# A change to a kernel

A Trainium2 kernel in raw Bass. Each change is traced through the code before it is run; then its result is given, and at the end why.

## The inputs

From the reference program:

~~~python
D_MODEL = 1024
BATCH = 1
SEQ = 512
DEPTH = 2
GROUP_WIDTH = D_MODEL // 4
HEAD_DIM = 64
N_HEADS_A = GROUP_WIDTH // HEAD_DIM
DIFF_DH = HEAD_DIM // 2
N_HEADS_B = GROUP_WIDTH // HEAD_DIM
CONV_CH = GROUP_WIDTH
CONV_GROUPS = 4
CONV_K = 31
N_HEADS_D = GROUP_WIDTH // HEAD_DIM
DILATED_CFG = ((128, 1), (512, 4), (2048, 16))
GRID_W = 64
NA_KH_MAX = 8
NA_KW = 16
ROPE_THETA = 10000.0
Q_BLOCK = 128
N_GROUPS = 4
EXPERTS_PER_GROUP = 8
N_EXPERTS = N_GROUPS * EXPERTS_PER_GROUP
TOP_K_INNER = 2
D_EXPERT = D_MODEL // 2
MOE_BLOCK = 256
EPS = 1e-6
NEG_INF = -1e30
W_A = 3 * N_HEADS_A * HEAD_DIM
W_B = 3 * N_HEADS_B * HEAD_DIM
W_C = 2 * CONV_CH
W_D = 3 * N_HEADS_D * HEAD_DIM
P_IN = W_A + W_B + W_C + W_D
kernel_name = "hybrid_parallel_mixer_hmoe_block"
F32 = jnp.float32
_drawn_inputs = setup_inputs
def setup_inputs(seed: int = 0) -> dict:
    key = jax.random.key(seed)
    ks = jax.random.split(key, 24)
    L, D = DEPTH, D_MODEL
    nrm = lambda k, shp, sc: jax.random.normal(k, shp, F32) * sc
    return {
        "x": nrm(ks[0], (BATCH, SEQ, D), 1.0),
        "c": nrm(ks[1], (BATCH, D), 1.0),
        "w_ada": nrm(ks[2], (L, D, 6 * D), 0.5 * D ** -0.5),
        "b_ada": nrm(ks[3], (L, 6 * D), 0.01),
        "g_norm1": 1.0 + nrm(ks[4], (L, D), 0.05),
        "g_norm2": 1.0 + nrm(ks[5], (L, D), 0.05),
        "w_in": nrm(ks[6], (L, D, P_IN), D ** -0.5),
        "diff_lambda": nrm(ks[7], (L, 4, DIFF_DH), 0.1),
        "diff_subln": 1.0 + nrm(ks[8], (L, 2 * DIFF_DH), 0.05),
        "na_rpb": nrm(ks[9], (L, N_HEADS_B, 2 * NA_KH_MAX - 1, 2 * NA_KW - 1), 0.05),
        "conv_dw": nrm(ks[10], (L, CONV_K, CONV_CH), CONV_K ** -0.5),
        "conv_b": nrm(ks[11], (L, CONV_CH), 0.01),
        "conv_norm_g": 1.0 + nrm(ks[12], (L, CONV_CH), 0.05),
        "conv_norm_b": nrm(ks[13], (L, CONV_CH), 0.01),
        "w_out": nrm(ks[14], (L, D, D), D ** -0.5),
        "w_router_group": nrm(ks[15], (L, D, N_GROUPS), D ** -0.5),
        "w_router_expert": nrm(ks[16], (L, N_GROUPS, D, EXPERTS_PER_GROUP), D ** -0.5),
        "w_exp_gate": nrm(ks[17], (L, N_EXPERTS, D, D_EXPERT), D ** -0.5),
        "w_exp_up": nrm(ks[18], (L, N_EXPERTS, D, D_EXPERT), D ** -0.5),
        "w_exp_down": nrm(ks[19], (L, N_EXPERTS, D_EXPERT, D), D_EXPERT ** -0.5),
        "g_final": 1.0 + nrm(ks[20], (D,), 0.05),
    }
def setup_inputs(seed=0):
    import zlib
    import numpy as np
    out = dict(_drawn_inputs(seed))
    spreads = {}
    factors = {'b_ada': 3.309,
     'g_norm1': 3.564,
     'diff_lambda': 6.464,
     'diff_subln': 4.313,
     'na_rpb': 8.0,
     'conv_b': 8.0,
     'conv_norm_g': 5.059,
     'conv_norm_b': 24.344}
    for name, (base, spread) in spreads.items():
        noise = np.random.default_rng([zlib.crc32(name.encode()), seed]).standard_normal(out[name].shape)
        drawn = base * np.exp(spread * noise) if base else spread * noise
        out[name] = jnp.asarray(drawn.astype(out[name].dtype))
    for name, factor in factors.items():
        out[name] = (out[name] * factor).astype(out[name].dtype)
    return out
~~~

## The kernel

This version passes the check below. Parts that the changes do not touch are left out, as marked.

~~~python
import itertools
from contextlib import ExitStack
import concourse.bass as bass
from concourse import mybir
ALU = mybir.AluOpType
ACT = mybir.ActivationFunctionType
AX_X = mybir.AxisListType.X
F32 = mybir.dt.float32
I32 = mybir.dt.int32
U32 = mybir.dt.uint32
P = 128
D, S, DEPTH = 1024, 512, 2
TT = S // P
KD = D // P
NMOD = 6
GW = D // 4
HD = 64
# ... lines 18 to 24 left out
NG, EPG = 4, 8
NE = NG * EPG
# ... lines 27 to 34 left out
SLOTS = 6
# ... lines 36 to 43 left out
CONSTS = {"ident": 128, "before": 128, "groupmean": 128, "ones": 1, "iota": P, "ids": 2 * TT, "bit": NE, "first": NG,
# ... lines 45 to 49 left out
NCONST = _n
# ... lines 51 to 81 left out
ADA_NEXT = [[(l + 1, u) for u in range(NORM1_UNITS) if l + 1 < DEPTH] for l in range(DEPTH)]
# ... lines 83 to 98 left out
NBUF = SLOTS + 4
NEXP = 3 * NE
TURN = NBUF
# ... lines 102 to 105 left out
    ring, experts, last = [], [], None
# ... lines 107 to 122 left out
    return next(at[unit] for at in RING if unit in at)
# ... lines 124 to 140 left out
def plan_banks():
    used, at = [0] * 8, {}
# ... lines 143 to 150 left out
        assert key not in at
        at[key] = (b, used[b])
# ... lines 153 to 220 left out
def program(nc, a):
    bank_of = plan_banks()
    ctx = ExitStack()
    with ctx:
        def sb(name, shape, dt=F32):
            return ctx.enter_context(nc.sbuf_tensor(name, shape, dt))
        def sem(name):
            return ctx.enter_context(nc.semaphore(name))
        def dram(name, shape, dt=F32):
            return nc.dram_tensor(name, shape, dt, kind="Internal").ap()
        xn2_d = [dram(f"xn2_d{l}", (S, D)) for l in range(DEPTH)]
        yexp_d = [dram(f"yexp_d{l}", (2 * S, D)) for l in range(DEPTH)]
        ps = ctx.enter_context(nc.psum_tensor("ps", [P, 8, 512], F32))
# ... lines 234 to 236 left out
        x = sb("x", [P, TT, D])
        gate = sb("gate", [P, 2, D])
        hT = sb("hT", [P, KD, S])
        yT = hT
        arena = sb("arena", [P, 9216])
# ... lines 242 to 248 stand in the diff
        hid = arena[:, 5632:5632 + DE]
        hidT = arena[:, 6144:6144 + DE].rearrange("p (c s) -> p c s", c=KE)
        sqA = v["A"].rearrange("p t c -> p (t c)").rearrange("p (f s) -> p f s", f=2)
        late_probs = v["D"].rearrange("p t c -> p (t c)").rearrange("p (f s) -> p f s", f=2)
        masks = sb("masks", [P, 2, S])
        bias_t = [qkT[g].rearrange("p f s -> p (f s)") for g in "DA"]
        probs = work[:, 0:NPROB * S].rearrange("p (i s) -> p i s", i=NPROB)
# ... lines 256 to 268 left out
        C = {k: cst[:, C_AT[k]:C_AT[k] + w] for k, w in CONSTS.items()}
# ... lines 270 to 283 left out
        rstd = sb("rstd", [P, TT])
# ... lines 285 to 297 left out
        rt = z[:, 0, 200:280]
# ... lines 299 to 302 left out
        hots = hots5[:, 0:TT * NE].rearrange("p (t e) -> p t e", t=TT)
        sums = prob[3][:, 0:TT * NE + NE].rearrange("p (t e) -> p t e", t=TT + 1)
        rkc = prob[1][:, 256:256 + TT * NE + NE]
        rk = rkc[:, 0:TT * NE].rearrange("p (t e) -> p t e", t=TT)
        hotr = prob[2][:, 0:2 * TT * NE].rearrange("p (k t e) -> p k t e", k=2, t=TT)
        over = sb("over", [P, DEPTH], I32)
# ... lines 309 to 315 stand in the diff
        pieces = [[(0, arena[:, 6656:8704])], [(2048, arena[:, 8704:9216]), (2560, masks[:, 1, :]), (3072, gate[:, 0, :])]]
        weight_rows = [[place[:, 512 * i:512 * i + 512] for i in range(KD)] for place in places] \
            + [[piece[:, i:i + 512] for part in pieces for at, piece in part for i in range(0, piece.shape[1], 512)]]
        gfin = [(0, cst[:, C_AT["cosA"]:C_AT["cosA"] + 768]), (768, rT[:, :, :].rearrange("p i q -> p (i q)"))]
        dil = masks[:, :, :].rearrange("p a s -> p (a s)")[:, 0:2 * S - P]
        list_parts = prob[3][:, 0:P]
        lst = masks[:, 0, 0:P].bitcast(I32)
        gidx = masks[:, 0, P:2 * P].bitcast(I32)
        empty = masks[:, 0, 2 * P:3 * P]
        gcolumn = sb("gcolumn", [P, 1], I32)
        scolumn = sb("scolumn", [P, 1], I32)
        slot_in = [sem(f"slot_in{s}") for s in range(SLOTS)]
        half_in = [[sem(f"place{i}_half{h}_in") for i in range(NBUF)] for h in range(2)]
        gate_up_half, down_half = sem("gate_up_half_used"), sem("down_half_used")
        filled = [sem(f"bank_filled{b}") for b in range(8)]
# ... lines 331 to 335 left out
        dve_chain, pool_chain = sem("dve_chain"), sem("pool_chain")
# ... lines 337 to 357 left out
        mixed, mixed_last = sem("mixed"), sem("mixed_last")
        router_ready = sem("router_ready")
        xn_out = sem("xn_out")
# ... lines 361 to 368 stand in the diff
        over_ready = sem("over_ready")
        over_w = [sem(f"over_weights{l}") for l in range(DEPTH)]
        over_xg = [sem(f"over_tokens{l}") for l in range(DEPTH)]
# ... lines 372 to 380 left out
        def bank(key):
            return ps[:, bank_of[key][0], :]
        def bank4(key):
            return bank(key).rearrange("p (a s) -> p a s", a=4)
        def fills(ins, key):
            ins.then_inc(filled[bank_of[key][0]], 1)
        def drains(ins, key):
            ins.then_inc(drained[bank_of[key][0]], 1)
        def await_filled(eng, key):
            eng.wait_ge(filled[bank_of[key][0]], bank_of[key][1] + 1)
        def await_drained(eng, key):
            eng.wait_ge(drained[bank_of[key][0]], bank_of[key][1] + 1)
        def await_free(eng, key):
            if bank_of[key][1]:
                eng.wait_ge(drained[bank_of[key][0]], bank_of[key][1])
# ... lines 396 to 411 left out
        def await_unit_probs(eng, l, u):
            if u < 2:
                await_filled(eng, (l, "qkT", "B", TT - 1))
            elif u == FIRST_U["A"] + 2:
                await_filled(eng, (l, "o", PAIR_OF[LAST_U["D"]]))
# ... lines 417 to 429 left out
        def by_width(eng, words, it, j, body):
            with eng.If(((words[j] >> it) & 1) > 0):
                body(P)
            with eng.Else():
                body(HALF)
# ... lines 435 to 441 left out
            n -= NPROB
            if n >= 0:
                await_filled(eng, (l, "qkT", GROUPS[n // TT], n % TT))
# ... lines 445 to 451 stand in the diff
                key = (l, "logits" if t < TT - 1 else "last_logits")
                if t in (0, TT - 1):
                    await_filled(dve, key)
                ins = dve.scalar_tensor_tensor(lg[:, t, :], bank(key)[:, NLOG * t:NLOG * t + NLOG], rstd[:, t:t + 1], shift_row,
                                               ALU.mult, ALU.add)
# ... lines 457 to 461 left out
            def r3(first, n=NG):
                return rt[:, first:first + TT * n].rearrange("p (t n) -> p t n", t=TT)
            def spread(first, n):
                return view(z, 200 + first, [[W, P], [1, TT], [0, n]])
            diff, dv, gmax, pgrp = 0, 16, 20, 24
            eq, vmax, hotg, e01 = 28, 44, 48, 64
            link(dve.tensor_reduce(rt[:, gmax:gmax + TT], gl, AX_X, ALU.max))
            dve.tensor_tensor(r3(diff), gl, spread(gmax, NG), ALU.subtract).then_inc(rin_ready, 1)
# ... lines 470 to 485 left out
            dve.tensor_tensor(rt[:, dv:dv + TT], top8[:, :, 1], top8[:, :, 0], ALU.subtract).then_inc(rin_ready, 1)
            e2 = rt[:, e01:e01 + 2 * TT].rearrange("p (k t) -> p k t", k=2)
            found = rt[:, eq:eq + 2 * TT].rearrange("p (k t) -> p k t", k=2)
# ... lines 489 to 491 left out
            iota = view(cst, C_AT["iota"], [[NCONST, P], [0, TT], [1, NE]])
# ... lines 493 to 497 left out
            for t in range(1, TT):
                ins = dve.tensor_tensor(sums[:, t + 1, :], sums[:, t, :], hots[:, t, :], ALU.add)
# ... lines 500 to 502 left out
            dve.tensor_tensor(slot_val[:, :, 0:NE], hot.rearrange("p k t e -> p (k t) e"),
                              view(cst, C_AT["ids"], [[NCONST, P], [1, 2 * TT], [0, NE]]), ALU.mult)
            key = (l, "rank")
# ... lines 506 to 511 stand in the diff
            rank, blk, beq = z[:, 0, 340:348], z[:, 0, 348:356], z[:, 0, 356:356 + 2 * TT * NBLK]
            link(dve.tensor_reduce(rank, hotr.rearrange("p k t e -> p (k t) e"), AX_X, ALU.add))
            def slot_of_rank():
                return dve.tensor_tensor(slot_hot, view(cst, C_AT["iota"], [[NCONST, P], [0, 2 * TT], [1, P]]),
                                         view(z, 340, [[W, P], [1, 2 * TT], [0, P]]), ALU.is_equal)
            if ADA_NEXT[l]:
                await_filled(dve, (l + 1, "mods", 0))
            slot_of_rank().then_inc(slots_ready, 1)
# ... lines 520 to 524 left out
            link(dve.tensor_reduce(widef[:, NE:NE + 2], widef[:, 0:NE].rearrange("p (i j) -> p j i", j=2), AX_X, ALU.add))
            link(dve.tensor_copy(wide[l][:, :], widef[:, NE:NE + 2]))
            link(dve.tensor_reduce(rt[:, 40:41], rkc[:, TT * NE:], AX_X, ALU.max))
            dve.tensor_scalar(over[:, l:l + 1], rt[:, 40:41], CAP + 0.5, None, ALU.is_ge).then_inc(over_ready, 1)
            link(dve.tensor_scalar(blk, rank, float(CAP), None, ALU.is_ge))
            for b in range(2, NBLK):
                link(dve.scalar_tensor_tensor(blk, rank, float(CAP * b), blk, ALU.is_ge, ALU.add))
# ... lines 532 to 537 stand in the diff
            def slot_lists(key, c0, c1):
                await_filled(dve, key)
                lists = bank(key)[:, c0:c1]
# ... lines 541 to 578 stand in the diff
                dve.wait_ge(filled[4], at(4, e) + 1)
                if not isinstance(e, int) or e >= 1:
                    dve.wait_ge(filled[1], at(1, e))
                for q in range(4):
                    k = 4 + q
                    last = dve.tensor_scalar(xgT[:, k, :], ps[:, 4, P * q:P * q + P], modc[:, 3, k:k + 1],
                                             modc[:, 2, k:k + 1], ALU.mult, ALU.add)
                last.then_inc(drained[4], 1)
            def expert_hidden(e, it, j):
                def body(w):
                    dve.wait_ge(filled[1], at(1, e) + 1)
                    dve.wait_ge(drained[0], at(0, e) + 1)
                    if not isinstance(e, int) or e >= 1:
                        dve.wait_ge(filled[2], at(2, e))
                    dve.tensor_tensor(hid[0:w, :], ps[P - w:P, 1, :], sil[0:w, :], ALU.mult).then_inc(drained[1], 1)
                by_width(dve, words, it, j, body)
            def expert_rows(e, it, j):
                def body(w):
                    dve.wait_ge(filled[5], at(5, e) + 1)
                    if not isinstance(it, int) or it >= 1 or l:
                        dve.wait_ge(yrow_out[j], 16 * it + 16 * l * HE)
                    dve.tensor_tensor(yexp[j][0:w, 0:512], ps[0:w, 5, :], gate[0:w, 1, 0:512], ALU.mult).then_inc(drained[5], 1)
# ... lines 601 to 621 stand in the diff
            expert_hidden(NE - 1, HE - 1, 1)
            expert_rows(NE - 2, HE - 1, 0)
            expert_rows(NE - 1, HE - 1, 1)
            with on_overflow(dve, l):
                with dve.Fori(0, NE * (NBLK - 1)) as n:
# ... lines 627 to 633 left out
                    dve.tensor_tensor(hid, ps[:, 1, :], sil, ALU.mult).then_inc(over_dve[l], 1)
                    dve.wait_ge(over_pe[l], 4 * n + 4)
                    dve.tensor_tensor(yexp[0], ps[:, 5:7, :].rearrange("p b n -> p (b n)"), gate[:, 1, :], ALU.mult).then_inc(over_dve[l], 1)
        block = ctx.enter_context(nc.Block())
        @block.sync
        def _(sp):
            def await_expert_used(lo, e, c):
                b = (0, 1, 6)[c]
                sp.wait_ge(filled[b], expert_bank(lo, b) + e + 1)
            def await_ring_read(l, old):
                kind, m, u = ORDER[old]
                if kind == "ada" and (m, u) in ADA_NEXT[l]:
                    sp.wait_ge(next_ready, ADA_NEXT[l].index((m, u)) + 1)
                else:
                    await_filled(sp, last_use(old))
            def load(unit, dst, src):
# ... lines 650 to 655 left out
                sp.dma_start(dst, src).then_inc(slot_in[ring_slot(unit)], 16)
# ... lines 657 to 659 left out
            sp.dma_start(ca[:, :], a["c"].rearrange("b (p k) -> (b p) k", k=KD)).then_inc(consts_in, 16)
            sp.dma_start(cst[:, :], a["consts"]).then_inc(consts_in, 16)
            for u in range(NORM1_UNITS):
                load_ada(0, u)
                if u == 1:
                    sp.dma_start(x[:, :, :], a["x"].rearrange("b (t p) d -> p (b t) d", p=P)).then_inc(x_in, 16)
            def load_rows(l):
                with on_overflow(sp, l):
                    sp.wait_ge(over_out[l], 16 * NE * (NBLK - 1))
                for j in range(2):
                    sp.wait_ge(yrow_out[j], 16 * HE * (l + 1))
                yv = yexp_d[l].rearrange("(k t p) d -> t k p d", k=2, p=P)
                for t in range(0, TT, 2):
                    sp.dma_start(yrow[t][1], yv[t, 1]).then_inc(yrow_in[t], 16)
            for l in range(DEPTH):
                for n, (c0, w) in enumerate(WIN_COLS):
                    unit = UNIT["win", l, n]
                    if l and n == 2:
                        load_rows(l - 1)
                        sp.wait_ge(yrow_in[TT - 2], 16 * l)
                        sp.wait_ge(yrow_in[TT - 1], 16 * l)
# ... lines 681 to 692 left out
                def load_piece(c, e, n):
                    at, piece = pieces[1][n]
                    sp.dma_start(piece, flat[c][e][:, at:at + piece.shape[1]]).then_inc(half_in[1][PIECES], 16)
                def load_half(m, e, h):
# ... lines 697 to 702 left out
                    sp.dma_start(dst, flat[c][e][:, n * h:n * h + n]).then_inc(half_in[h][b], 16)
                def await_first_free(b):
# ... lines 705 to 708 left out
                    if b == FEATURES:
                        await_filled(sp, (l, "last_logits"))
                    if b == PIECES:
                        await_filled(sp, (l, "o", NPAIR - 1))
# ... lines 713 to 723 stand in the diff
                        load_piece(gate_piece % 3, gate_piece // 3, LAST_PIECES - 1)
                    await_first_free(b)
                    load_half(m, m // 3, 0)
                    if b == PIECES:
# ... lines 728 to 731 left out
                def expert_unit(it, m):
                    old = m - NBUF
                    c, e = old % 3, old // 3
                    b = (0, 1, 6)[c]
                    sp.wait_ge(down_half if c == 2 else gate_up_half, TURN * it + (NE * l + e + 1))
# ... lines 737 to 743 stand in the diff
                        expert_unit(it, m)
                for m in (0, 1, 3, 4, 2, 5):
                    expert_unit(NE // TURN, m)
                with on_overflow(sp, l):
                    sp.wait_ge(filled[6], expert_bank(l, 6) + NE)
                    sp.wait_ge(filled[1], expert_bank(l, 1) + NE)
                    with sp.Fori(0, NBLK - 1) as b, sp.Fori(0, NE) as e:
                        sp.wait_ge(over_xg[l], 16 * NE * b + 16 * e + 16)
                        for c in range(3):
                            sp.dma_start(ring[:, c, :, :].rearrange("p k n -> p (k n)"), flat[c][e]).then_inc(over_w[l], 16)
                    sp.wait_ge(over_pe[l], 4 * NE * (NBLK - 1))
            load_rows(DEPTH - 1)
            for t in range(TT):
                sp.wait_ge(fin_ready, t + 1)
                sp.dma_start(a["out"].rearrange("b (t p) d -> t p (b d)", p=P)[t], x[:, t, :]).then_inc(out_done, 16)
            sp.wait_ge(out_done, 16 * TT)
        @block.gpsimd
        def _(pool):
            chain = [0]
            def link(ins):
                chain[0] += 1
                ins.then_inc(pool_chain, 1)
                pool.wait_ge(pool_chain, chain[0])
            last_token, last_row = pool.to_reg(S - 1), pool.to_reg(2 * S - 1)
            pool.memset(z[:, :, 0:HALO], 0.0).then_inc(halo_ready, 1)
            pool.memset(z[:, :, HALO + S:], 0.0).then_inc(halo_ready, 1)
            for l in range(DEPTH):
# ... lines 771 to 774 left out
                for n in range(2):
                    row = (3 * n + 2) * D
                    pool.dma_start(gate[:, n, :], view(a["b_ada"], l * NMOD * D + row, [[0, P], [1, D]])).then_inc(params_in, 16)
# ... lines 778 to 785 left out
                for f in range(2):
                    pool.wait_ge(conv_silu, 2 * l + f + 1)
                    pool.tensor_copy(yT[:, FIRST_F["C"] + f, :], z[:, f, HALO:HALO + S]).then_inc(conv_ready, 1)
# ... lines 789 to 796 left out
                for t in range(TT - 1):
                    for n in range(2):
                        await_drained(pool, (l, "out", t, n))
                        xh = x[:, t, 512 * n:512 * n + 512]
                        pool.tensor_tensor(xh, xh, tmp[:, n, :], ALU.add).then_inc(mixed, 1)
                if l == DEPTH - 1:
                    for n in range(2):
                        await_drained(pool, (l, "out", TT - 1, n))
# ... lines 805 to 836 stand in the diff
                    for j in range(2):
                        pool.wait_ge(yrow_out[j], 16 * HE * (l + 1))
# ... lines 839 to 845 stand in the diff
                        pool.drain()
                        pool.indirect_dma_start(yexp_d[l], bass.IndirectOffsetOnAxis(ap=scolumn[:, :], axis=0),
                                                yexp[0], None, bounds_check=last_row, oob_is_err=False)\
# ... lines 849 to 851 left out
        def _(pe):
            ident = C["ident"]
            def product(out, lhs, rhs, n=KD):
                for k in range(n):
                    last = pe.matmul(out, lhs(k), rhs(k), start=(k == 0), stop=(k == n - 1))
                return last
            def transposed_x(l, which, tiles=range(TT)):
                for t in tiles:
# ... lines 860 to 863 left out
                    for half in range(2):
                        key = (l, f"xT{which}", t, half)
                        await_free(pe, key)
# ... lines 867 to 870 left out
            def ada(l, u):
                key, unit = (l, "ada", u), UNIT["ada", l, u]
                await_unit(pe, unit)
                await_free(pe, key)
# ... lines 875 to 880 left out
            def mod(l, u, part):
                key = (l, "mod", u)
                await_drained(pe, (l, "ada", u))
                await_free(pe, key)
# ... lines 885 to 900 left out
            def idle_products(n, b):
                for _ in range(n):
                    pe.matmul(ps[:, b, :], ident, cst[:, 0:512], start=True, stop=True)
# ... lines 904 to 914 left out
            for l in range(DEPTH):
                if l:
                    await_drained(pe, (l - 1, "more_lists"))
                    idle_products(16, 7)
                    transposed_x(l, 1, range(2))
                def conv_inputs():
                    unit = UNIT["win", l, 1]
                    await_unit(pe, unit)
                    for i in range(4):
                        key = (l, "conv_in", i)
                        await_free(pe, key)
                        c0 = GW * (1 - i % 2) + P * (i // 2)
                        fills(product(bank(key), lambda k: slot(unit)[:, k, c0:c0 + P], lambda k: hT[:, k, :]), key)
                def qk_turn(g, t):
# ... lines 929 to 931 left out
                    await_free(pe, key)
# ... lines 933 to 1005 left out
                def attend(u):
# ... lines 1007 to 1024 left out
                    for kt in range(TT):
                        for h in range(2):
                            c0 = HD * (2 * hp + h)
# ... lines 1028 to 1030 left out
                def mean_a(f):
                    key = (l, "meanA", f)
                    pe.wait_ge(sqA_ready, l + 1)
                    await_free(pe, key)
                    fills(pe.matmul(bank(key), C["groupmean"], sqA[:, f, :], start=True, stop=True), key)
                def out_part(t, n, ks):
                    key, unit = (l, "out", t, n), UNIT["wout", l, n]
                    if ks[0] == K_OUT[0]:
                        await_unit(pe, unit)
                        await_free(pe, key)
# ... lines 1041 to 1045 left out
                for i in range(NSTEP):
# ... lines 1047 to 1057 left out
                    if i == NU:
                        await_drained(pe, (l, "o", PAIR_OF[LAST_U["D"]]))
# ... lines 1060 to 1068 left out
                def logits(t):
                    key = (l, "logits" if t < TT - 1 else "last_logits")
                    if t in (0, TT - 1):
                        await_free(pe, key)
                    for half in range(2):
                        await_drained(pe, (l, "xT2", t, half))
# ... lines 1075 to 1083 left out
                for t in range(TT + 2):
# ... lines 1085 to 1087 left out
                    if t == 0:
                        key = (l, "router_shift")
                        pe.wait_ge(router_ready, 2 * (l + 1))
                        await_free(pe, key)
# ... lines 1092 to 1096 left out
                def mods(n):
                    key = (l + 1, "mods", n)
                    await_free(pe, key)
                    for h in range(2):
                        pe.wait_ge(next_ready, 2 * n + h + 1)
                        for k in range(KD):
                            last = pe.matmul(bank(key)[HALF * h:HALF * h + HALF, k:k + 1], next_sum[2 * n + h][:, k:512:KD], C["ones"],
                                             start=True, stop=True, tile_position=(0, HALF * h))
                    fills(last, key)
# ... lines 1106 to 1108 left out
                if not ADA_NEXT[l]:
                    idle_products(5, 1)
                key = (l, "rank")
                pe.wait_ge(hots_ready, l + 1)
                await_free(pe, key)
# ... lines 1114 to 1139 stand in the diff
                    return e + expert_bank(l, b)
                def expert(q, n):
# ... lines 1142 to 1156 stand in the diff
                    b = BUF[l][m % NBUF]
                    step = 16 * (LAST_PIECES if b == PIECES and h else 1)
                    pe.wait_ge(half_in[h][b], 3 * step * q + step * (uses_before(l, b) + m // NBUF + 1))
                def weights_of(n, c):
                    return weight_rows[BUF[l][(3 * n + c) % NBUF]]
# ... lines 1162 to 1173 left out
                def gate_up(q, n):
# ... lines 1175 to 1179 left out
                    def body(w):
                        pe.wait_ge(drained[3], at(3, e) + 1)
                        pe.wait_ge(drained[4], at(4, e) + 1)
                        for c in range(2):
                            await_bank_free(c, e)
                        ends = pair(w, [bank_e(0), bank_e(1)], lambda k: xgT[:, k, :],
                                    lambda c, k: weights[c][k], KD, arrived, gate_up_half)
                        for c in range(2):
                            ends[c].then_inc(filled[c], 1)
                    by_width(pe, words, TURN // 2 * q + n // 2, j, body)
                def turn_hidden(q, n):
                    e, j = expert(q, n), n % 2
                    pe.wait_ge(drained[1], at(1, e) + 1)
# ... lines 1193 to 1195 left out
                    last.then_inc(filled[2], 1)
                def down(q, n):
                    e, j = expert(q, n), n % 2
                    weights = weights_of(n, 2)
                    def body(w):
                        pe.wait_ge(drained[2], at(2, e) + 1)
                        for half in range(2):
                            await_bank_free(5 + half, e)
                        ends = pair(w, [bank_e(5), bank_e(6)], lambda k: hidT[:, k, :],
                                    lambda c, k: weights[2 * k + c], KE, lambda h: half_arrived(q, n, 2, h), down_half)
# ... lines 1206 to 1222 stand in the diff
                turn_hidden(NE // TURN, 1)
                down(NE // TURN, 1)
                with on_overflow(pe, l):
# ... lines 1226 to 1232 stand in the diff
                        pe.wait_ge(over_w[l], 48 * n + 48)
                        for c in range(2):
                            last = product(bank_e(c), lambda k: xgT[:, k, :], lambda k: ring[:, c, k, :])
                        last.then_inc(over_pe[l], 1)
# ... lines 1237 to 1246 left out
        def _(act):
# ... lines 1248 to 1252 left out
            def root_mean_square(t, before):
# ... lines 1254 to 1256 left out
                act.activation(s, s, ACT.Sqrt, scale=1.0 / D, bias=C["eps"]).then_inc(sq_ready, 1)
# ... lines 1258 to 1278 left out
            def combine(l):
                yv = yexp_d[l].rearrange("(k t p) d -> t k p d", k=2, p=P)
                act.activation(spare[:, 0:1], C["eps"], ACT.Sqrt)
                act.wait_ge(yrow_out[0], 16 * HE * (l + 1))
                act.wait_ge(yrow_out[1], 16 * (HE * (l + 1) - 1))
                for t in range(TT):
                    act.dma_start(yrow[t][0], yv[t, 0]).then_inc(lower_in[t], 16)
                act.wait_ge(yrow_out[1], 16 * HE * (l + 1))
# ... lines 1287 to 1295 left out
            for l in range(DEPTH):
# ... lines 1297 to 1408 left out
                def at(b, e):
                    return e + expert_bank(l, b)
                def expert_tokens(e, j):
                    act.wait_ge(filled[3], at(3, e) + 1)
                    if not isinstance(e, int) or e >= 1:
                        act.wait_ge(filled[1], at(1, e))
                    for q in range(4):
                        last = act.activation(xgT[:, q, :], ps[:, 3, P * q:P * q + P], ACT.Identity,
                                              scale=modc[:, 3, q:q + 1], bias=modc[:, 2, q:q + 1])
                    last.then_inc(drained[3], 1)
# ... lines 1419 to 1462 left out
        def _(dve):
            chain = [0]
            def link(ins):
                chain[0] += 1
                ins.then_inc(dve_chain, 1)
                dve.wait_ge(dve_chain, chain[0])
# ... lines 1469 to 1513 left out
            def mods_out(l, m):
# ... lines 1515 to 1530 left out
            for l in range(DEPTH):
# ... lines 1532 to 1542 left out
                def tap(count):
                    for f, k in itertools.islice(taps, count):
# ... lines 1545 to 1548 left out
                        ins = dve.scalar_tensor_tensor(conv[f], z[:, f, k:k + S], w, conv[f], ALU.mult, ALU.add)
# ... lines 1550 to 1588 left out
                def sum_of_rows(unit, acc, ready):
                    await_unit(dve, unit)
                    link(dve.tensor_scalar(acc, slot(unit)[:, 0, :], csil[:, 0:1], None, ALU.mult))
                    for k in range(1, KD):
                        ins = dve.scalar_tensor_tensor(acc, slot(unit)[:, k, :], csil[:, k:k + 1], acc, ALU.mult, ALU.add)
# ... lines 1594 to 1642 left out
                def maxima(u):
# ... lines 1644 to 1653 left out
                    for h in range(2):
# ... lines 1655 to 1661 left out
                        drains(dve.tensor_tensor_reduce(unit_probs(u)[h][:, :], bank(key), table, -HD ** -0.5 if g == "D" else -1.0, 3.0e38, ALU.add, ALU.min,
                                                        negm[:, n:n + 1]), key)
                        await_drained(dve, key)
                        dve.sem_inc(max_ready, 1)
                def sums_inverted(u):
                    dve.wait_ge(exp_ready, NEXPS * l + exps_before(u) + 2)
                    dve.reciprocal(rinv[:, 2 * u:2 * u + 2], lsum[:, 2 * u:2 * u + 2]).then_inc(rinv_ready, 1)
                def mix(u):
# ... lines 1670 to 1675 left out
                    dve.scalar_tensor_tensor(p0[:, :], p1[:, :], coef[:, 0:1], p0[:, :], ALU.mult, ALU.add).then_inc(mix_ready, 1)
# ... lines 1677 to 1727 left out
                dve.tensor_reduce(shift_sum, shifted.rearrange("p k e -> p e k"), AX_X, ALU.add).then_inc(router_ready, 1)
                for t in range(TT + 1):
                    if t < TT:
                        for n in range(2):
# ... lines 1732 to 1736 left out
                            if t == TT - 1:
                                await_drained(dve, key)
                                xh = x[:, t, 512 * n:512 * n + 512]
                                dve.tensor_tensor(xh, xh, tmp[:, n, :], ALU.add).then_inc(mixed_last, 1)
# ... lines 1741 to 1745 left out
                        drains(dve.tensor_copy(shift_row, bank(key)[:, 0:NLOG]), key)
                    if t:
                        mixed_turned(l, t - 1)
                    if t < TT:
# ... lines 1750 to 1757 stand in the diff
                for t in range(TT):
                    dve.wait_ge(yrow_in[t], 16 * (l + 1))
                    dve.scalar_tensor_tensor(x[:, t, :], yrow[t][1], gates[:, 1, t:t + 1], x[:, t, :], ALU.mult, ALU.add)\
                        .then_inc(x_done, 1)
# ... lines 1762 to 1779 left out
def shape_constants():
# ... lines 1781 to 1786 left out
    out["iota"] = np.tile(np.arange(P), (P, 1))
# ... lines 1788 to 1798 left out
    out["fold32"] = np.tile(np.eye(32), (4, 1))
# ... lines 1800 to 1825 left out
~~~

## The check

Each version is built for the chip and then run in the instruction-level simulator with its race detector on. The run must end, and the outputs must be finite and agree with the reference within bounds. A version can fail by a data race, a semaphore race, a deadlock, NaN or inf, wrong values, a read of memory that it has not written, or a refusal by the build. The simulator fills memory that was never written with NaN and refuses most reads of bytes that still belong to an earlier tile.

## Change 1, to the kernel above

~~~diff
--- before.py
+++ after.py
@@ -242,7 +242,7 @@
         xs = arena[:, 0:TT * D].rearrange("p (t d) -> p t d", t=TT)
         qkT = {g: arena[:, 2048 * i:2048 * i + 2048].rearrange("p (f s) -> p f s", f=4) for i, g in enumerate(GROUPS)}
         v = {g: arena[:, 6144 + 1024 * i:7168 + 1024 * i].rearrange("p (t c) -> p t c", t=TT) for i, g in enumerate(GROUPS)}
-        xg = [arena[:, D * j:D * j + D] for j in range(2)]
+        xg = arena[:, 0:D]
         xgT = arena[:, 2048:2048 + D].rearrange("p (k s) -> p k s", k=KD)
         yexp = [arena[:, 3072 + D * j:3072 + D * j + D] for j in range(2)]
         sil = arena[:, 5120:5120 + DE]
@@ -309,7 +309,9 @@
         wide = [sb(f"wide{l}", [1, 2], I32) for l in range(DEPTH)]
         widef = z[0:1, 1, 320:320 + NE + 2]
         gates = sb("gates", [P, 2, TT])
-        slot_hot = arena[:, 5120:6144].rearrange("p (n r) -> p n r", r=P)
+        slot_hot = arena[:, 1024:2048].rearrange("p (n r) -> p n r", r=P)
+        picks = [arena[:, S * j:S * j + S].rearrange("p (t r) -> p t r", t=TT) for j in range(2)]
+        places_of = z[:, 1, 360:360 + TT * NE].rearrange("p (t e) -> p t e", t=TT)
         slot_val = arena[:, 4096:5120].rearrange("p (n r) -> p n r", r=P)
         places = [ring[:, i, :, :].rearrange("p k n -> p (k n)") for i in range(SLOTS)] \
             + [home[:, :, :].rearrange("p k n -> p (k n)"), hT[:, :, :].rearrange("p k n -> p (k n)"), work[:, :]]
@@ -361,8 +363,8 @@
         rin_ready, rexp_ready = sem("rin_ready"), sem("rexp_ready")
         hots_ready = sem("hots_ready")
         slots_ready = sem("slots_ready")
-        gidx_ready, more_ready = sem("gidx_ready"), sem("more_ready")
-        xg_in = [sem(f"xg_in{j}") for j in range(2)]
+        rows_ready, more_ready = sem("rows_ready"), sem("more_ready")
+        pick_ready = sem("pick_ready")
         yrow_out = [sem(f"yrow_out{j}") for j in range(2)]
         lower_in = [sem(f"lower_rows_in{t}") for t in range(TT)]
         yrow_in = [sem(f"upper_rows_in{t}") for t in range(TT)]
@@ -445,7 +447,12 @@
         def expert_bank(l, b):
             return bank_of[(l, "exp", b)][1]
         HE = NE // 2
-        def route(dve, link, mods_out, l):
+        def pick(dve, e, j):
+            for t in range(TT):
+                at = places_of[:, t, e:e + 1] if isinstance(e, int) else places_of[:, t, bass.ds(e, 1)]
+                last = dve.tensor_scalar(picks[j][:, t, :], C["iota"], at, rstd[:, t:t + 1], ALU.is_equal, ALU.mult)
+            last.then_inc(pick_ready, 1)
+        def route(dve, link, mods_out, l, first_tokens):
             dve.memset(sums[:, 0, :], 0.0)
             link(dve.memset(hots5[:, TT * NE:], 0.0))
             for t in range(TT):
@@ -506,6 +513,10 @@
             await_filled(dve, key)
             drains(dve.tensor_copy(rkc, bank(key)[:, 0:TT * NE + NE]), key)
             await_drained(dve, key)
+            link(dve.scalar_tensor_tensor(places_of, rk, 1.0, hots, ALU.add, ALU.mult))
+            link(dve.tensor_scalar(places_of, places_of, -1.0, None, ALU.add))
+            dve.wait_ge(xn_out, 16 * TT * (l + 1))
+            pick(dve, 0, 0)
             for k in range(2):
                 last = dve.tensor_tensor(hotr[:, k], hot[:, k], rk, ALU.mult)
             link(last)
@@ -532,6 +543,7 @@
             key = (l, "list_parts")
             await_filled(dve, key)
             drains(dve.tensor_copy(list_parts, bank(key)[:, 0:P]), key)
+            first_tokens()
             link(dve.scalar_tensor_tensor(rank, blk, -float(CAP), rank, ALU.mult, ALU.add))
             link(dve.tensor_tensor(beq.rearrange("p (n b) -> p n b", b=NBLK), view(cst, C_AT["iota"], [[NCONST, P], [0, 2 * TT], [1, NBLK]]),
                                    view(z, 348, [[W, P], [1, 2 * TT], [0, NBLK]]), ALU.is_equal))
@@ -541,38 +553,38 @@
                 link(dve.tensor_scalar(empty[:, c0:c1], lists, 0.5, NO_SLOT + 1.0, ALU.is_lt, ALU.mult))
                 drains(dve.scalar_tensor_tensor(lst[:, c0:c1], lists, -1.0, empty[:, c0:c1], ALU.add, ALU.add), key)
                 await_drained(dve, key)
-                link(dve.tensor_scalar(gidx[:, c0:c1], lst[:, c0:c1], S, -S, ALU.is_ge, ALU.mult))
-                return dve.tensor_tensor(gidx[:, c0:c1], lst[:, c0:c1], gidx[:, c0:c1], ALU.add)
-            slot_lists((l, "lists"), 0, NE).then_inc(gidx_ready, 1)
+            slot_lists((l, "lists"), 0, NE)
+            dve.sem_inc(rows_ready, 1)
             link(dve.tensor_tensor(hotr.rearrange("p k t e -> p (k t) e"), hot.rearrange("p k t e -> p (k t) e"),
                                    view(cst, C_AT["ids"], [[NCONST, P], [1, 2 * TT], [0, NE]]), ALU.mult))
             for b in range(1, NBLK):
                 last = slot_values(b)
             link(last)
             slot_of_rank().then_inc(slots_ready, 1)
-            dve.wait_ge(rexp_ready, 2 * (l + 1))
-            link(dve.tensor_reduce(rt[:, pgrp:pgrp + TT], r3(diff), AX_X, ALU.add))
-            link(dve.tensor_scalar(gates[:, 0, :], rt[:, dv:dv + TT], 1.0, None, ALU.add))
-            link(dve.tensor_tensor(gates[:, 0, :], gates[:, 0, :], rt[:, pgrp:pgrp + TT], ALU.mult))
-            link(dve.reciprocal(gates[:, 0, :], gates[:, 0, :]))
-            link(dve.tensor_tensor(gates[:, 1, :], gates[:, 0, :], rt[:, dv:dv + TT], ALU.mult))
-            kept, moved = rt[:, 36:40], rt[:, 44:48]
-            dve.tensor_tensor(kept, found[:, 0], found[:, 1], ALU.is_lt)
-            link(dve.tensor_tensor(moved, found[:, 0], found[:, 1], ALU.is_gt))
-            parts = [rt[:, hotg + TT * i:hotg + TT * i + TT] for i in range(4)]
-            for i in range(2):
-                dve.tensor_tensor(parts[2 * i], gates[:, i, :], kept, ALU.mult)
-                last = dve.tensor_tensor(parts[2 * i + 1], gates[:, 1 - i, :], moved, ALU.mult)
-            link(last)
-            for i in range(2):
-                link(dve.tensor_tensor(gates[:, i, :], parts[2 * i], parts[2 * i + 1], ALU.add))
             def rest():
                 for n in range(len(ADA_NEXT[l]) // 2):
                     mods_out(l + 1, n)
-                link(slot_lists((l, "more_lists"), NE, P))
-                dve.sem_inc(more_ready, 1)
+                dve.wait_ge(rexp_ready, 2 * (l + 1))
+                link(dve.tensor_reduce(rt[:, pgrp:pgrp + TT], r3(diff), AX_X, ALU.add))
+                link(dve.tensor_scalar(gates[:, 0, :], rt[:, dv:dv + TT], 1.0, None, ALU.add))
+                link(dve.tensor_tensor(gates[:, 0, :], gates[:, 0, :], rt[:, pgrp:pgrp + TT], ALU.mult))
+                link(dve.reciprocal(gates[:, 0, :], gates[:, 0, :]))
+                link(dve.tensor_tensor(gates[:, 1, :], gates[:, 0, :], rt[:, dv:dv + TT], ALU.mult))
+                kept, moved = rt[:, 36:40], rt[:, 44:48]
+                dve.tensor_tensor(kept, found[:, 0], found[:, 1], ALU.is_lt)
+                link(dve.tensor_tensor(moved, found[:, 0], found[:, 1], ALU.is_gt))
+                parts = [rt[:, hotg + TT * i:hotg + TT * i + TT] for i in range(4)]
+                for i in range(2):
+                    dve.tensor_tensor(parts[2 * i], gates[:, i, :], kept, ALU.mult)
+                    last = dve.tensor_tensor(parts[2 * i + 1], gates[:, 1 - i, :], moved, ALU.mult)
+                link(last)
+                for i in range(2):
+                    link(dve.tensor_tensor(gates[:, i, :], parts[2 * i], parts[2 * i + 1], ALU.add))
+                slot_lists((l, "more_lists"), NE, P)
+                link(dve.tensor_scalar(gidx[:, NE:P], lst[:, NE:P], S, -S, ALU.is_ge, ALU.mult))
+                dve.tensor_tensor(gidx[:, NE:P], lst[:, NE:P], gidx[:, NE:P], ALU.add).then_inc(more_ready, 1)
             return rest
-        def experts_dve(dve, l, rest):
+        def experts_dve(dve, link, mods_out, l):
             def at(b, e):
                 return e + expert_bank(l, b)
             def expert_tokens(e, j):
@@ -601,21 +613,28 @@
                     dve.wait_ge(filled[6], at(6, e) + 1)
                     dve.tensor_tensor(yexp[j][0:w, 512:D], ps[P - w:P, 6, :], gate[0:w, 1, 512:D], ALU.mult).then_inc(drained[6], 1)
                 by_width(dve, words, it, j, body)
-            expert_tokens(0, 0)
+            def expert_pick(e, j):
+                pick(dve, e, j)
+            rest = route(dve, link, mods_out, l, lambda: expert_tokens(0, 0))
             words = wide_words(dve, l)
-            rest()
+            expert_pick(1, 1)
             expert_hidden(0, 0, 0)
             expert_tokens(1, 1)
+            rest()
+            expert_pick(2, 0)
             expert_rows(0, 0, 0)
             expert_hidden(1, 0, 1)
             expert_tokens(2, 0)
+            expert_pick(3, 1)
             expert_rows(1, 0, 1)
             expert_hidden(2, 1, 0)
             expert_tokens(3, 1)
             with dve.Fori(1, HE - 1) as it:
+                expert_pick(2 * it + 2, 0)
                 expert_rows(2 * it, it, 0)
                 expert_hidden(2 * it + 1, it, 1)
                 expert_tokens(2 * it + 2, 0)
+                expert_pick(2 * it + 3, 1)
                 expert_rows(2 * it + 1, it, 1)
                 expert_hidden(2 * it + 2, it + 1, 0)
                 expert_tokens(2 * it + 3, 1)
@@ -713,11 +732,11 @@
                         sp.wait_ge(yA_ready, l + 1)
                     if b == WORK:
                         sp.wait_ge(slots_ready, 2 * l + 2)
-                        sp.wait_ge(xg_in[0], 16 * (l * HE + 1))
+                        await_filled(sp, (l, "lists"))
                         if ADA_NEXT[l]:
                             await_filled(sp, (l + 1, "mods", 1))
                 gate_piece = BUF[l].index(PIECES)
-                for m in range(NBUF):
+                def first_load(m):
                     b = BUF[l][m]
                     if b == FEATURES:
                         await_drained(sp, (l, "out", TT - 1, 1))
@@ -737,7 +756,12 @@
                     load_half(m, TURN * it + m // 3, 0)
                     sp.wait_ge(filled[b], TURN * it + (expert_bank(l, b) + e + 1))
                     load_half(m, TURN * it + m // 3, 1)
-                for m in range(NBUF, 3 * TURN):
+                for m in range(NBUF - 1):
+                    first_load(m)
+                for m in range(NBUF, NBUF + 2):
+                    expert_unit(0, m)
+                first_load(NBUF - 1)
+                for m in range(NBUF + 2, 3 * TURN):
                     expert_unit(0, m)
                 with sp.Fori(1, NE // TURN) as it:
                     for m in range(3 * TURN):
@@ -805,32 +829,18 @@
                     for c0, part in gfin:
                         pool.dma_start(part, view(a["g_final"], c0, [[0, P], [1, part.shape[1]]])).then_inc(gfin_in, 16)
                 pool.wait_ge(xn_out, 16 * TT * (l + 1))
-                for j in range(2):
-                    link(pool.memset(xg[j], 0.0))
                 words = wide_words(pool, l)
-                def gather(e):
+                def scatter(e):
                     def body(w):
                         if e == 0:
-                            pool.wait_ge(gidx_ready, l + 1)
-                        if e >= 2:
-                            pool.wait_ge(filled[4], expert_bank(l, 4) + e - 1)
-                        pool.indirect_dma_start(xg[e % 2][0:w, :], None, xn2_d[l],
-                                                bass.IndirectOffsetOnAxis(ap=gidx[0:w, e:e + 1], axis=0),
-                                                bounds_check=last_token, oob_is_err=False).then_inc(xg_in[e % 2], 16)
-                    by_width(pool, words, e // 2, e % 2, body)
-                def scatter(e):
-                    def body(w):
+                            pool.wait_ge(rows_ready, l + 1)
                         pool.wait_ge(drained[5], expert_bank(l, 5) + e + 1)
                         pool.wait_ge(drained[6], expert_bank(l, 6) + e + 1)
                         pool.indirect_dma_start(yexp_d[l], bass.IndirectOffsetOnAxis(ap=lst[0:w, e:e + 1], axis=0),
                                                 yexp[e % 2][0:w, :], None, bounds_check=last_row, oob_is_err=False)\
                             .then_inc(yrow_out[e % 2], 16)
                     by_width(pool, words, e // 2, e % 2, body)
-                for e in range(2):
-                    gather(e)
                 for e in range(NE):
-                    if e + 2 < NE:
-                        gather(e + 2)
                     scatter(e)
                 pool.wait_ge(more_ready, l + 1)
                 with on_overflow(pool, l):
@@ -839,7 +849,7 @@
                     with pool.Fori(0, NE * (NBLK - 1)) as n:
                         pool.tensor_copy(gcolumn[:, :], gidx[:, bass.ds(n + NE, 1)])
                         pool.drain()
-                        pool.indirect_dma_start(xg[0], None, xn2_d[l], bass.IndirectOffsetOnAxis(ap=gcolumn[:, :], axis=0),
+                        pool.indirect_dma_start(xg, None, xn2_d[l], bass.IndirectOffsetOnAxis(ap=gcolumn[:, :], axis=0),
                                                 bounds_check=last_token, oob_is_err=False).then_inc(over_xg[l], 16)
                         pool.wait_ge(over_dve[l], 3 * n + 3)
                         pool.tensor_copy(scolumn[:, :], lst[:, bass.ds(n + NE, 1)])
@@ -1114,26 +1124,6 @@
                 n = TT * NE + NE
                 pe.matmul(bank(key)[:, 0:n], ones, sums.rearrange("p t e -> p (t e)"), start=True, stop=False)
                 fills(pe.matmul(bank(key)[:, 0:n], C["before"], hots5, start=False, stop=True), key)
-                if ADA_NEXT[l]:
-                    mods(1)
-                else:
-                    idle_products(2, 1)
-                key = (l, "list_parts")
-                pe.wait_ge(slots_ready, 2 * l + 1)
-                await_free(pe, key)
-                for r in range(2):
-                    for q in range(4):
-                        last = pe.matmul(bank(key)[NE * q:NE * q + NE, 0:P], slot_val[:, 4 * r + q, 0:NE], slot_hot[:, 4 * r + q, :],
-                                         start=(r == 0), stop=(r == 1), tile_position=(0, NE * q))
-                fills(last, key)
-                key = (l, "lists")
-                await_free(pe, key)
-                fills(pe.matmul(bank(key)[:, 0:NE], list_parts, C["fold32"], start=True, stop=True), key)
-                idle_products(3, 1)
-                key = (l, "more_lists")
-                pe.wait_ge(slots_ready, 2 * l + 2)
-                await_free(pe, key)
-                fills(product(bank(key)[:, NE:P], lambda n: slot_hot[:, n, :], lambda n: slot_val[:, n, NE:P], n=2 * TT), key)
                 def bank_e(b):
                     return ps[:, b, :]
                 def at(b, e):
@@ -1142,15 +1132,17 @@
                     return TURN * q + n
                 def await_bank_free(b, e):
                     pe.wait_ge(drained[b], at(b, e))
-                def turn_tokens(q, n):
+                def pick_tokens(q, n):
                     e, j = expert(q, n), n % 2
-                    pe.wait_ge(xg_in[j], 8 * TURN * q + 16 * (l * HE + n // 2 + 1))
+                    pe.wait_ge(pick_ready, NE * l + e + 1)
                     for half in range(2):
                         b = 3 + half
                         await_bank_free(b, e)
-                        for q in range(4):
-                            k = 4 * half + q
-                            last = pe.transpose(bank_e(b).rearrange("p (a s) -> p a s", a=4)[:, q, :], xg[j][:, k:D:KD], ident)
+                        for i in range(4):
+                            k = 4 * half + i
+                            for t in range(TT):
+                                last = pe.matmul(bank_e(b)[:, P * i:P * i + P], x[:, t, k:D:KD], picks[j][:, t, :],
+                                                 start=(t == 0), stop=(t == TT - 1))
                         last.then_inc(filled[b], 1)
                 def half_arrived(q, n, c, h):
                     m = 3 * n + c
@@ -1206,17 +1198,35 @@
                         for c in range(2):
                             ends[c].then_inc(filled[5 + c], 1)
                     by_width(pe, words, TURN // 2 * q + n // 2, j, body)
+                pick_tokens(0, 0)
+                key = (l, "list_parts")
+                pe.wait_ge(slots_ready, 2 * l + 1)
+                await_free(pe, key)
+                for r in range(2):
+                    for q in range(4):
+                        last = pe.matmul(bank(key)[NE * q:NE * q + NE, 0:P], slot_val[:, 4 * r + q, 0:NE], slot_hot[:, 4 * r + q, :],
+                                         start=(r == 0), stop=(r == 1), tile_position=(0, NE * q))
+                fills(last, key)
+                if ADA_NEXT[l]:
+                    mods(1)
+                else:
+                    idle_products(2, 1)
+                key = (l, "lists")
+                await_free(pe, key)
+                fills(pe.matmul(bank(key)[:, 0:NE], list_parts, C["fold32"], start=True, stop=True), key)
                 words = wide_words(pe, l)
-                turn_tokens(0, 0)
-                idle_products(1, 1)
                 gate_up(0, 0)
-                turn_tokens(0, 1)
+                pick_tokens(0, 1)
+                key = (l, "more_lists")
+                pe.wait_ge(slots_ready, 2 * l + 2)
+                await_free(pe, key)
+                fills(product(bank(key)[:, NE:P], lambda n: slot_hot[:, n, :], lambda n: slot_val[:, n, NE:P], n=2 * TT), key)
                 with pe.Fori(0, NE // TURN) as q:
                     for n in range(TURN):
                         turn_hidden(q, n)
                         down(q, n)
                         gate_up(q, n + 1)
-                        turn_tokens(q, n + 2)
+                        pick_tokens(q, n + 2)
                 turn_hidden(NE // TURN, 0)
                 gate_up(NE // TURN, 1)
                 down(NE // TURN, 0)
@@ -1226,7 +1236,7 @@
                     with pe.Fori(0, NE * (NBLK - 1)) as n:
                         pe.wait_ge(over_xg[l], 16 * n + 16)
                         for k in range(KD):
-                            last = pe.transpose(ps[:, 3 + k // 4, P * (k % 4):P * (k % 4) + P], xg[0][:, k:D:KD], ident)
+                            last = pe.transpose(ps[:, 3 + k // 4, P * (k % 4):P * (k % 4) + P], xg[:, k:D:KD], ident)
                         last.then_inc(over_pe[l], 1)
                         pe.wait_ge(over_act[l], 3 * n + 1)
                         pe.wait_ge(over_dve[l], 3 * n + 1)
@@ -1750,8 +1760,7 @@
                         normalise(l, 2, [t])
                     if t == TT - 2:
                         product_behind(3)
-                rest = route(dve, link, mods_out, l)
-                experts_dve(dve, l, rest)
+                experts_dve(dve, link, mods_out, l)
                 for t in range(TT):
                     dve.wait_ge(lower_in[t], 16 * (l + 1))
                     link(dve.scalar_tensor_tensor(x[:, t, :], yrow[t][0], gates[:, 0, t:t + 1], x[:, t, :], ALU.mult, ALU.add))
~~~

### Trace

1. Hunks in order.
- `xg` becomes one tile, arena 0:1024.
- `slot_hot` moves from arena 5120:6144 to 1024:2048. New `picks[0]`=0:512, `picks[1]`=512:1024, `places_of`=z[:,1,360:488].
- Semaphores `gidx_ready`, `xg_in` become `rows_ready`, `pick_ready`.
- New `pick`: four `tensor_scalar` ops on the Vector engine.
- `route` computes `places_of`, waits `xn_out`, picks expert 0, and calls `first_tokens()` after draining `list_parts`.
- Gate arithmetic and `gidx[:, NE:P]` move into `rest`; `rest` moves after `expert_tokens(1, 1)`.
- The sync queue waits for `lists` instead of `xg_in`, and loads units 10 and 11 before unit 9.
- Pool loses the memsets and the gathers.
- PE: `turn_tokens` becomes `pick_tokens` (banks 3, 4); `list_parts`, `mods(1)`, `lists`, `more_lists` are reordered.
- Overflow uses `xg`; the call site changes.

2. Is the product the old gather? Old: transpose of `xg[j][:, k:D:KD]`, so out[m, r] is feature 8m+k of slot r. New: `x[:, t, k:D:KD]` stationary [128,128], `picks[j][:, t, :]` moving [128,128]; out[m, r] = sum over p, t of x[p,t,8m+k]·pick[p,t,r]. The layout agrees with `modc[:, 3, k:k + 1]`. `pick` is `(iota == place) * rstd`. `rstd` already scales the logits of this norm, `bank(key)...rstd[:, t:t + 1]`, so x·rstd is the normalised row. Each nonempty slot has one nonzero term; an empty slot gives 0.

3. Is the place right? `(rk + 1) * hots - 1` is rk where chosen, −1 elsewhere. The list code uses `hot * rk` summed as `rank` and compares it with the same iota, so slot numbers agree. Ranks of 128 and above match no iota entry, which spans P. The overflow block handles those through `gidx` columns 32 to 127, the only columns still written; `bass.ds(n + NE, 1)` starts at 32.

4. Same-engine reads: `places_of` is written twice, each under `link`, which waits `dve_chain`. `rkc` is followed by `await_drained`. So the pointer scalars are not stale. Both scalars are fp32 [P,1], satisfying the Trainium skill's rule (the Vector engine) that two pointer scalars share a dtype. A pointer scalar at a register-held column, `places_of[:, t, bass.ds(e, 1)]`, is new; the passing code has a register-held column in `gidx[:, bass.ds(n + NE, 1)]` as a stream operand. The Trainium skill does not say whether the builder takes it as a scalar; a residual doubt.

5. Bytes of `places_of`: `widef` ends at 354 in row 1, below 360; `rank`, `blk`, `beq` and `rt` are in row 0. The halo memsets touch only the ends. Lines 285 to 297 and 299 to 302 are left out, so another tenant of z row 1 cannot be excluded.

6. Arena. `picks` and `slot_hot` lie in `xs` tiles 0 and 1. `dve.wait_ge(xn_out, 16 * TT * (l + 1))` precedes the first pick, waits the full DMA count, and logits have already been consumed, so `xs` is no longer read. `sil` (5120:5632) and `hid` no longer overlap `slot_hot`, which matters because `more_lists` is now multiplied after `gate_up(0, 0)`. `slot_val` still overlaps `yexp[1]` (4096:5120); its first expert write is `expert_rows(1, ...)`, after `down` of expert 1, which is after `more_lists` on PE. No clash.

7. Reuse of `picks`. Pick 2 writes `picks[0]` after `expert_tokens(0)`, which waited `filled[4]`, incremented by the last matmul of pick_tokens(0). Pick 3 follows `expert_tokens(1)`. In the loop, it=1: pick 4 follows tokens 2, pick 5 follows tokens 3; it=7: 16 and 17; it=14: 30 and 31. Total 32 per layer. PE waits `NE * l + e + 1`: layer 0 runs 1..32, layer 1 33..64, one incrementing engine. PE's last call is q=2, n=9: e = 20+11 = 31. The counts match.

8. PSUM accumulation: four column groups share a bank, each with `start` at t=0. The Trainium skill's PSUM page says `first_mm` clears bits over the whole bank on the quadrants the matmul writes, harmful for two open groups that both use it in one bank and quadrant. Here each group ends at t=3 before the next starts, and data are not cleared.

9. Does PE read x safely? x is finished through `mixed`/`mixed_last` before the norm that yields logits, which precede `pick_ready`. Later writes of x on the Vector engine follow `expert_tokens(31)`, which waited `filled[4]`. Ordered on both sides.

10. Cycle at the start? DVE: pick 0, `slots_ready`, `list_parts` drain, tokens 0, `lists`, `slots_ready` second, pick 1, hidden 0, tokens 1, `rest`. PE: pick_tokens 0, `list_parts`, `mods(1)`, `lists`, gate_up 0, pick_tokens 1, `more_lists`. PE's pick_tokens 1 needs pick 1 and tokens 0 drained; both come earlier. `rest` needs `more_lists`, which PE reaches after pick_tokens 1. PE then does hidden 0, down 0, gate_up 1, and pick_tokens 2 needs pick 2, right after `rest`. No cycle from these waits.

11. Do bank counts still match the unchanged `plan_banks`? If `list_parts` or `lists` were on bank 3 or 4, `await_bank_free(3, 0)` would wait for a drain not yet possible. If `mods` were on bank 0, gate_up 0 would wait for `rest`, a cycle. The assignment is left out. Partial evidence: `idle_products(..., 1)` writes bank 1 untracked among these uses, so they are not there. `idle_products(16, 7)` after draining `more_lists` suggests bank 7 for it. In the old order `mods` drained after `lists`, so `mods` cannot share a bank with `list_parts` or `lists`, and swapping them changes no count. `mods` on 3 or 4 would have stalled the old `expert_tokens(0)`. Bank 0 for `mods` and banks 3, 4 for the lists stay unseen; no printed line puts them there.

12. Weight loads: unit 10 waits `gate_up_half` ≥ NE·l+1 and `filled` of expert 0; unit 11 likewise. Expert 0 uses units 0, 1, 2, all before. Unit 9 is expert 3's gate, so nothing before it needs it. WORK waits `slots_ready` 2l+2, which the Vector engine gives without needing any expert weight, and `lists` filled means PE has read `list_parts`. Later gate arithmetic uses `rt` in z, not work. Closed.

13. Pool: `rows_ready` is raised after `await_drained` of `lst`, in program order; scatter 0 waits it in both width branches. Overflow's DMA into `xg` (over `picks`) follows `yrow_out` for all experts, hence all pick matmuls. `words` is assigned before the closures that read it are called; `first_tokens` does not use it.

14. No printed line gives a fault. The riskiest new access is pick e+2 overwriting `picks[j]`, closed by `dve.wait_ge(filled[4], at(4, e) + 1)`. Remaining doubts, in order: a deadlock from unseen bank assignments, an unseen tenant of z, and the register-indexed scalar. The forecast is a pass.

Verdict before the run: it passes the check (chance of passing: 75 in 100).

### Result

The version passed the check. It also gave the right result on a Trainium2 chip.

## Why change 1 passed

A near version failed with a data race:

~~~text
RaceCondition: Single-core race (core 0)
READ(z) without proper synchronization with prior op WRITE(z) which is DVE instruction #575, but this READ is only synchronized with DVE instructions through #567.
Prior Instruction I-11992 : DVE TensorCopy out=[dt.float32@z_set+1032:[[1084, 128], [1, 4]]] in=[dt.float32@z_set:R[DVE_tmp_11999][[1084, 128], [32, 4]]]  update:S[dve_chain]++1
[cut]
~~~

From that version to this one:

~~~diff
--- before.py
+++ after.py
@@ -313,5 +313,4 @@
         picks = [arena[:, S * j:S * j + S].rearrange("p (t r) -> p t r", t=TT) for j in range(2)]
         places_of = z[:, 1, 360:360 + TT * NE].rearrange("p (t e) -> p t e", t=TT)
-        place_now = z[:, 1, 490:490 + 2 * TT].rearrange("p (j t) -> p j t", j=2)
         slot_val = arena[:, 4096:5120].rearrange("p (n r) -> p n r", r=P)
         places = [ring[:, i, :, :].rearrange("p k n -> p (k n)") for i in range(SLOTS)] \
@@ -449,12 +448,8 @@
             return bank_of[(l, "exp", b)][1]
         HE = NE // 2
-        def pick(dve, link, l, e, j):
-            if isinstance(e, int):
-                at = places_of[:, :, e]
-            else:
-                at = place_now[:, j, :]
-                link(dve.tensor_copy(at, places_of[:, :, bass.ds(e, 1)].rearrange("p t e -> p (t e)")))
+        def pick(dve, e, j):
             for t in range(TT):
-                last = dve.tensor_scalar(picks[j][:, t, :], C["iota"], at[:, t:t + 1], rstd[:, t:t + 1], ALU.is_equal, ALU.mult)
+                at = places_of[:, t, e:e + 1] if isinstance(e, int) else places_of[:, t, bass.ds(e, 1)]
+                last = dve.tensor_scalar(picks[j][:, t, :], C["iota"], at, rstd[:, t:t + 1], ALU.is_equal, ALU.mult)
             last.then_inc(pick_ready, 1)
         def route(dve, link, mods_out, l, first_tokens):
@@ -522,5 +517,5 @@
             link(dve.tensor_scalar(places_of, places_of, -1.0, None, ALU.add))
             dve.wait_ge(xn_out, 16 * TT * (l + 1))
-            pick(dve, link, l, 0, 0)
+            pick(dve, 0, 0)
             for k in range(2):
                 last = dve.tensor_tensor(hotr[:, k], hot[:, k], rk, ALU.mult)
@@ -620,5 +615,5 @@
                 by_width(dve, words, it, j, body)
             def expert_pick(e, j):
-                pick(dve, link, l, e, j)
+                pick(dve, e, j)
             rest = route(dve, link, mods_out, l, lambda: expert_tokens(0, 0))
             words = wide_words(dve, l)
~~~

The weakest place was the per-partition scalar that `pick` reads inside `dve.Fori(1, HE - 1)`. This version reads `places_of[:, t, bass.ds(e, 1)]` directly. Both writes of `places_of` precede the loop, and each passes through `link`, so no write of that scalar happens inside the loop.

The near version copied the column into `place_now` under `link`. The message names that copy: its output at `z_set+1032` is 542 + 490, `place_now` with j=0, its input offset is a register, and it updates `dve_chain`. It names z as the tensor read; the reader is likely the following `tensor_scalar`.

The rule comes from the code: `link` waits for `chain[0]`, a Python number fixed when the body is built. The body holds two copies. If the first waits for N+1 and the second for N+2, then from the second trip the semaphore already stands at N+2, so the wait for N+1 passes at once. The trip that failed is not printed; likely the second.

The Trainium skill's VectorE page says queue order and DRAIN do not make such a same-engine scalar read safe. `pick_ready`, by contrast, is awaited at `NE * l + e + 1`, which grows with the trip.

The trace in hindsight. The forecast was right. Step 4 decided it: `places_of` "is written twice, each under `link`", both times before the loop. It did not observe that a `link` inside the loop body would stop protecting, which is what the near version met.

Step 11 rested on left-out bank assignments and step 5 on left-out users of z; step 2 inferred the normalised row from the logits. The pass settles that the builder takes a register-held column as a scalar, that the bank order does not deadlock, and that no z tenant clashes visibly. Step 14 ranked `picks` reuse as riskiest; the near version broke at its copy of the register-held column. Step 4's residual doubt was a different one, whether the builder takes that column as a scalar.

To carry over. When a change adds an instruction to a runtime loop, check whether any semaphore wait in the body uses a Python count fixed at build time, because from the second trip that wait may already be met; a scalar written and waited for before the loop, and read directly, needs none there.
